# Two-layer conditioned trunk with attention, gated delta rule and feed-forward blocks

A Trainium2 kernel in Tile, and a series of changes to it. Each change is traced through the code, then its result is given.

The kernel runs two layers over 384 tokens held as eight [128, 384] residual tiles, with tokens in two streams of 128 and 256. Each layer normalises and modulates `x`, projects it with `mm3` (three float32r matmuls on high and low halves), and feeds branches that `merge` gates into `yacc`, followed by the output projection and a squared-ReLU feed-forward. TensorE writes PSUM banks from the pools tagged "c", "f", "g" and "o"; ScalarE and VectorE evacuate them, and weights arrive by DMA from the sync queue. The delta-rule branch handles three chunks and two directions, building masked decay matrices `E` from a PSUM bank `gr`. All semaphores and slot waits are generated from the recorded tile accesses, while the "chain" and "fill" streams set only priorities.

## The inputs

The reference program's inputs, by name, type and shape:

~~~text
x_prompt: float32 [1, 128, 1024]
x_sample: float32 [1, 256, 1024]
cache_a_k: float32 [1, 2, 128, 2, 64]
cache_a_v: float32 [1, 2, 128, 2, 64]
cache_b_ckv: float32 [1, 2, 128, 256]
cache_b_krope: float32 [1, 2, 128, 32]
state_c: float32 [1, 2, 2, 4, 128, 128]
c: float32 [1, 1024]
c_ctx: float32 [1024]
norm1_g: float32 [2, 1024]
norm2_g: float32 [2, 1024]
w_ada: float32 [2, 1024, 6144]
b_ada: float32 [2, 6144]
w_in: float32 [2, 1024, 6576]
a_sink: float32 [2, 8]
b_gq: float32 [2, 384]
b_w_uq: float32 [2, 384, 768]
b_gkv: float32 [2, 256]
b_w_ukv: float32 [2, 256, 1024]
c_conv_w: float32 [2, 3, 1536]
c_a_log: float32 [2, 2, 4]
c_dt_bias: float32 [2, 2, 4]
c_onorm_g: float32 [2, 128]
w_branch: float32 [2, 3, 512, 1024]
w_out: float32 [2, 1024, 1024]
w_ff1: float32 [2, 1024, 4096]
w_ff2: float32 [2, 4096, 1024]
final_g: float32 [1024]
~~~

## The kernel

This version passes the check below. Parts that the changes do not touch are left out, as marked.

~~~python
from contextlib import ExitStack, contextmanager
import numpy as np
import concourse.bass as bass
import concourse.tile as tile
from concourse import mybir
from concourse._compat import with_exitstack
F32 = mybir.dt.float32
F32R = mybir.dt.float32r
BF16 = mybir.dt.bfloat16
I32 = mybir.dt.int32
AF = mybir.ActivationFunctionType
ALU = mybir.AluOpType
PSUM = bass.MemoryType.PSUM
DRAM = bass.MemoryType.DRAM
P = 128
DM = 1024
KT = DM // P
T = 384
SEQ = 128
DEPTH = 2
EPS = 1e-6
NEG = -1e30
A_SCALE = 64.0 ** -0.5
B_SCALE = 96.0 ** -0.5
STREAMS = ((0, slice(0, 128)), (1, slice(128, 384)))
PARTS = ((4, 2), (2, 1), (2, 1))
ADV = (2, 1, 3, 1, 0, 1, 0, 1, 2, 1, 2, 3)
C_ID, C_ONE, C_M5, C_MA, C_RA, C_RB = 0, 128, 256, 512, 1280, 1792
C_BD = 2304
N_CONST = 2432
Q_N1, Q_N2, Q_ADA, Q_GQ, Q_GKV, Q_CW, Q_ON, Q_SINK, Q_AL, Q_DT, Q_FG = 0, 8, 16, 64, 67, 69, 105, 106, 114, 122, 130
N_PRM = 138
@with_exitstack
def trunk(ctx: ExitStack, tc: tile.TileContext, A, O):
    nc = tc.nc
    V, S, G, PE = nc.vector, nc.scalar, nc.gpsimd, nc.tensor
    count = [0]
    def mk(pool, shape, tag, dt=F32, bufs=None):
        count[0] += 1
        return pool.tile(list(shape), dt, name=f"{tag}_{count[0]}", tag=tag, bufs=bufs)
    def sbuf(name, bufs=1):
        return ctx.enter_context(tc.tile_pool(name=name, bufs=bufs))
    def area(es, name, side="left"):
        return es.enter_context(tc.tile_pool(name=name, bufs=1, side=side, reuse_waits="tile"))
    def psum(name, bufs):
        return ctx.enter_context(tc.tile_pool(name=name, bufs=bufs, space=PSUM))
    streams = {}
    def phase(k):
        for i, name in enumerate(("chain", "fill", "last")):
            streams[name] = k * 1000000 + i * 300000
        tc.cur_priority = k * 1000000 + 900000
    @contextmanager
    def stream(name):
        saved, tc.cur_priority = tc.cur_priority, streams[name]
        yield
        streams[name], tc.cur_priority = tc.cur_priority, saved
# ... lines 57 to 60 left out
    dp = ctx.enter_context(tc.tile_pool(name="scratch", bufs=2, space=DRAM))
# ... lines 62 to 65 left out
    def bank(pool=None, tag="c"):
        return mk(pc if pool is None else pool, [P, 512], tag)
    def twin():
        t = mk(pf, [P, 2, 512], "f")
        return [t[:, i, :] for i in range(2)]
# ... lines 71 to 91 left out
    def load_x(l, src):
        es = ExitStack()
        xp = area(es, f"resid{l}")
        x[:] = [mk(xp, [P, T], f"x{k}") for k in range(KT)]
        for k in range(KT):
            nc.sync.dma_start(x[k], src[k])
        return es
    def weights(srcs, pool=None):
        for src in srcs:
            n = src.shape[1]
            raw = mk(wp, [P, 1024], "raw", bufs=3) if pool is None else mk(pool, [P, 768], "braw", bufs=1)
            nc.sync.dma_start(raw[:, :n], src)
            if pool is None:
                hi = mk(wp, [P, 1024], "whi", F32R, bufs=3)
                lo = mk(wp, [P, 1024], "wlo", F32R, bufs=2)
            else:
                hi = mk(pool, [P, 768], "bhi", F32R, bufs=2)
                lo = mk(pool, [P, 768], "blo", F32R, bufs=2)
            split(raw[:, :n], hi[:, :n], lo[:, :n])
            yield hi[:, :n], lo[:, :n]
    def split(src, hi, lo):
        S.copy(hi, src)
        V.tensor_tensor(out=lo, in0=src, in1=hi.bitcast(F32), op=ALU.subtract)
    def mm3(ps, wh, wl, rh, rl, start, stop):
        PE.matmul(ps, lhsT=wh, rhs=rh, start=start, stop=False)
        PE.matmul(ps, lhsT=wh, rhs=rl, start=False, stop=False)
        PE.matmul(ps, lhsT=wl, rhs=rh, start=False, stop=stop)
    def mm(ps, lhsT, rhs, start=True, stop=True):
        return PE.matmul(ps, lhsT=lhsT, rhs=rhs, start=start, stop=stop)
    def rsqrt(src, n, scale):
        v = mk(sp, [P, 24], "rs_v")[:, :n]
        y = mk(sp, [P, 24], "rs_y")[:, :n]
        t = mk(sp, [P, 24], "rs_t")[:, :n]
        V.tensor_scalar(out=v, in0=src, scalar1=scale, scalar2=EPS, op0=ALU.mult, op1=ALU.add)
        V.tensor_scalar(out=y.bitcast(I32), in0=v.bitcast(I32), scalar1=-0.5, scalar2=float(0x5F3759DF),
                        op0=ALU.mult, op1=ALU.add)
        V.tensor_tensor(out=t, in0=y, in1=y, op=ALU.mult)
        V.tensor_tensor(out=t, in0=t, in1=v, op=ALU.mult)
        V.scalar_tensor_tensor(out=t, in0=t, scalar=-10.0 / 3.0, in1=t, op0=ALU.add, op1=ALU.mult)
        V.scalar_tensor_tensor(out=y, in0=t, scalar=5.0, in1=y, op0=ALU.add, op1=ALU.mult)
        V.scalar_tensor_tensor(out=t, in0=y, scalar=-0.5 * 0.375 ** 3, in1=y, op0=ALU.mult, op1=ALU.mult)
        V.tensor_tensor(out=t, in0=t, in1=v, op=ALU.mult)
        V.scalar_tensor_tensor(out=y, in0=t, scalar=1.5 * 0.375, in1=y, op0=ALU.add, op1=ALU.mult)
        return y
    def pieces(y, name=""):
        n = y.shape[1]
        b = [mk(sp, [P, 24], f"{name}piece{i}", BF16)[:, :n] for i in range(3)]
        rest = mk(sp, [P, 24], "rest")[:, :n]
        V.tensor_copy(b[0], y)
        V.tensor_tensor(out=rest, in0=y, in1=b[0], op=ALU.subtract)
        V.tensor_copy(b[1], rest)
        V.tensor_tensor(out=b[2], in0=rest, in1=b[1], op=ALU.subtract)
        return b
    def rows(y, j0, n):
        ps = bank()
        for j in range(n):
            PE.transpose(ps[:, j * P:(j + 1) * P], y[:, j0 + j:j0 + j + 1].to_broadcast([P, P]), ident)
        return ps[:, :n * P]
    def sums(ps, sq):
        for j in range(3):
            mm(ps[:, j:j + 1], sq[:, j * P:(j + 1) * P], ones1)
    def rstd_rows(sq, scale):
        ps = bank()
        sums(ps, sq)
        return rows(rsqrt(ps[:, 0:3], 3, scale), 0, 3)
    def squares(tiles):
        acc = mk(sp, [P, T], "sqacc", bufs=1)
        S.activation(acc, tiles[0], AF.Square)
        for i, t in enumerate(tiles[1:]):
            sq = mk(sp, [P, T], "tmp")
            S.activation(sq, t, AF.Square)
            V.tensor_tensor(out=acc, in0=acc, in1=sq, op=ALU.add)
        return acc
    def hidden():
        return mk(hp, [P, T + 2], "hh", F32R, bufs=KT), mk(hp, [P, T + 2], "hl", F32R, bufs=KT)
    def modulated(rb, gp, sh, sh0, ks=range(KT)):
        his, los = [], []
        for k in ks:
            t = mk(sp, [P, T], "tmp")
            hi, lo = hidden()
            for s, c in STREAMS:
                V.scalar_tensor_tensor(out=t[:, c], in0=x[k][:, c], scalar=gp[:, k, s:s + 1], in1=rb[:, c],
                                       op0=ALU.mult, op1=ALU.mult)
                S.activation(hi[:, c], t[:, c], AF.Identity, bias=sh[:, sh0 + k, s:s + 1], scale=1.0)
                V.scalar_tensor_tensor(out=lo[:, c], in0=t[:, c], scalar=sh[:, sh0 + k, s:s + 1],
                                       in1=hi[:, c].bitcast(F32), op0=ALU.add, op1=ALU.subtract)
            his.append(hi)
            los.append(lo)
        return his, los
    def scaled(gp, sh, sh0):
        his, los = [], []
        for k in range(KT):
            hi, lo = hidden()
            for s, c in STREAMS:
                S.activation(hi[:, c], x[k][:, c], AF.Copy, scale=gp[:, k, s:s + 1])
                V.scalar_tensor_tensor(out=lo[:, c], in0=x[k][:, c], scalar=gp[:, k, s:s + 1],
                                       in1=hi[:, c].bitcast(F32), op0=ALU.mult, op1=ALU.subtract)
            split(sh[:, sh0 + k, :], hi[:, T:], lo[:, T:])
            his.append(hi)
            los.append(lo)
        return his, los
    def rope(dst, src, cos, sin, flip, n=P):
        a = mk(sp, [P, 256], "rp_a", bufs=1)[:n]
        b = mk(sp, [P, 256], "rp_b", bufs=1)[:n]
        V.tensor_tensor(out=a, in0=src, in1=cos[:n], op=ALU.mult)
        V.stream_shuffle(b, src, [i ^ flip for i in range(32)])
        V.tensor_tensor(out=b, in0=b, in1=sin[:n], op=ALU.mult)
        V.tensor_tensor(out=dst, in0=a, in1=b, op=ALU.add)
    cs = mk(cp, [P, KT, 32], "cs")
    V.memset(cs, 0.0)
    cth = mk(cp, [P, KT, 2], "cth")
    S.activation(cth, cT, AF.Tanh, scale=0.5)
    V.scalar_tensor_tensor(out=cth, in0=cth, scalar=1.0, in1=cT, op0=ALU.add, op1=ALU.mult)
    V.tensor_scalar(out=cs[:, :, 0:2], in0=cth, scalar1=0.5, scalar2=None, op0=ALU.mult)
    mods = {}
    ada_pool = [None, "araw", 2]
    def modulation(l, r, ps):
        tr = mk(sp, [P, 512], "diag", bufs=1).rearrange("p (b i) -> p b i", b=16)
        V.transpose(out=tr.rearrange("p b i -> p (b i)"), in_=ps)
        m = mods[l, r] = mk(sp, [P, 16, 2], f"mod{r}")
        bias = prm[l][:, Q_ADA + 16 * r:Q_ADA + 16 * r + 16].unsqueeze(2).to_broadcast([P, 16, 2])
        V.tensor_tensor(out=m, in0=tr[:, :, 0:2], in1=bias, op=ALU.add)
    def ada(l, rounds):
        for r in rounds:
            ps = bank(pg, "g")
            for k in range(KT):
                raws = []
# ... lines 219 to 222 left out
                def block(half, g):
                    rv = raws[half].rearrange("p (b g i) -> p g b i", b=8, g=4)
                    return mm(ps[32 * g:32 * g + 32, half * 256:half * 256 + 256].rearrange("p (b i) -> p b i", b=8),
                              cs[:, k, :], rv[:, g], start=k == 0 and half == 1, stop=k == KT - 1 and half == 0)
# ... lines 227 to 255 left out
                        def block(s, g):
                            av = acc[:, s, :].rearrange("p (b g i) -> p g b i", b=4, g=4)
                            return mm(ps[32 * g:32 * g + 32, q * 128:q * 128 + 128].rearrange("p (b i) -> p b i", b=4),
                                      pick[:, s, :], av[:, g], start=q == 0 and s == 1, stop=q == 3 and s == 0)
# ... lines 260 to 268 left out
    def gain(m, b0, l, off, tag):
        g = mk(sp, [P, KT, 2], tag)
        V.scalar_tensor_tensor(out=g, in0=m[:, b0:b0 + KT, :], scalar=1.0,
                               in1=prm[l][:, off:off + KT].unsqueeze(2).to_broadcast([P, KT, 2]),
                               op0=ALU.add, op1=ALU.mult)
        return g
    def residual(k, ps, m, b0):
        for s, c in STREAMS:
            V.scalar_tensor_tensor(out=x[k][:, c], in0=ps[:, c], scalar=m[:, b0 + k, s:s + 1], in1=x[k][:, c],
                                   op0=ALU.mult, op1=ALU.add)
    early = []
    def lead():
# ... lines 281 to 303 left out
        def advance(k1):
            for i, (wh, wl) in enumerate(tiles):
                for k in range(at[i], k1):
                    mm3(early[i], wh[:, k, :], wl[:, k, :], hh[k][:, :T], hl[k][:, :T], k == 0, k == KT - 1)
                at[i] = k1
# ... lines 309 to 337 left out
        return hh, hl
    def attend(pool, q, k, vals, mask, scale, sink, oT):
        nm = mk(pool, [P, 6], "at_nm", bufs=2)
        den = mk(pool, [P, 6], "at_den", bufs=2)
        ps_ = {}
        for n in range(3):
            sts = twin()
            for half, st in enumerate(sts):
                nk = k(half, n).shape[1]
                mm(st[:, :nk], q(half, n), k(half, n))
            for half, st in enumerate(sts):
                u = 3 * half + n
                sm = ps_[half, n] = mk(pool, [P, T], "at_p", bufs=6)
                init = sink[:, half:half + 1] if sink is not None else 3.0e38
                V.tensor_tensor_reduce(out=sm[:, :nk], in0=st[:, :nk],
                                       in1=mask(n) if mask(n) is not None else zeros.to_broadcast([P, nk]),
                                       scale=-scale, scalar=init, op0=ALU.add, op1=ALU.min, accum_out=nm[:, u:u + 1])
                S.activation(sm[:, :nk], sm[:, :nk], AF.Exp, bias=nm[:, u:u + 1], scale=-1.0, accum_out=den[:, u:u + 1])
        if sink is not None:
            es = mk(pool, [P, 6], "at_es", bufs=2)
            V.tensor_tensor(out=es.rearrange("p (h n) -> p h n", h=2), in0=nm.rearrange("p (h n) -> p h n", h=2),
                            in1=sink.unsqueeze(2).to_broadcast([P, 2, 3]), op=ALU.subtract)
            S.activation(es, es, AF.Exp)
            V.tensor_tensor(out=den, in0=den, in1=es, op=ALU.add)
        V.reciprocal(out=den, in_=den)
        pTs = []
        for half in range(2):
            pT = mk(pool, [P, 7 * P], "at_pT", bufs=2)
            for n in range(3):
                w = ps_[half, n][:, :k(half, n).shape[1]]
                S.activation(w, w, AF.Copy, scale=den[:, 3 * half + n:3 * half + n + 1])
            parts = [(n, c) for c in range(3) for n in (1, 2)] + [(0, 0)]
            for i, pt in zip((0, 4), twin()):
                some = parts[i:i + 4]
                for j, (n, c) in enumerate(some):
                    PE.transpose(pt[:, j * P:(j + 1) * P], ps_[half, n][:, c * P:(c + 1) * P], ident)
                w = len(some) * P
                (V.tensor_copy if i else S.copy)(pT[:, i * P:i * P + w], pt[:, :w])
            pTs.append(pT)
        half = (slice(0, 64), slice(64, 128))
        first = mm(oT[half[1], 0:P], vals(0)[0][:, half[1]], pTs[1][:, 6 * P:])
        with tc.issue_after(first.ins):
            mm(oT[half[0], 0:P], vals(0)[0][:, half[0]], pTs[0][:, 6 * P:])
            for c in range(3):
                for h in (1, 0):
                    r = half[h]
                    mm(oT[r, P:T], vals(1)[c][:, r], pTs[h][:, 2 * c * P:2 * (c + 1) * P], start=c == 0, stop=c == 2)
    for l in range(DEPTH):
        pl = prm[l]
        phase(4 * l)
        if l == 0:
            xs = load_x(0, A["xT"])
            hh, hl = lead()
        else:
            rb = rstd_rows(squares(x), 1.0 / DM)
            mod0 = mods[l, 0]
            gp1 = gain(mod0, KT, l, Q_N1, "gp1")
            xh, xl = scaled(gp1, mod0, 0)
            pss = []
            banks = twin() + [mk(pg, [P, 512], "g")]
            for ps, w in zip(banks, weights([A["w_small"][l]] + [A["w_in"][l, 11 + i] for i in range(2)])):
                wh, wl = (t.rearrange("p (k c) -> p k c", k=KT) for t in w)
                M = wh.shape[2]
                ps = ps[:M, :T + 2]
                for k in range(KT):
                    mm3(ps, wh[:, k, :], wl[:, k, :], xh[k], xl[k], k == 0, k == KT - 1)
                pss.append(ps)
            hh, hl = modulated(rb, gp1, mod0, 0)
            rbs = mk(sp, [P, T], "sqacc", bufs=1)
            S.copy(rbs, rb)
            early += pss
        xd = A["xT"]
        if l > 0:
            xd = mk(dp, [KT, P, T], "xd")
            for k in range(KT):
                nc.sync.dma_start(xd[k], x[k])
        xs.close()
        mix = ExitStack()
        brp = area(mix, f"br{l}", "right")
        phase(4 * l + 1)
        branches = [[], [], []]
        def win(t0, n):
            return weights(A["w_in"][l, t] for t in range(t0, t0 + n))
        def project(ws, M=P, n=T):
            wh, wl = next(ws)
            wh, wl = (w.rearrange("p (k c) -> p k c", k=KT) for w in (wh, wl))
            ps = mk(pg, [P, 512], "g")
            for k in range(KT):
                mm3(ps[:M, :n], wh[:, k, :], wl[:, k, :], hh[k][:, :n], hl[k][:, :n], k == 0, k == KT - 1)
            return ps[:M, :n]
        def merge(j, more=None, steps=(0, 0)):
            brh, brl = [], []
            for t in branches[j]:
                brh.append(mk(yp, [P, T], "brh", F32R, bufs=4))
                brl.append(mk(yp, [P, T], "brl", F32R, bufs=4))
                split(t, brh[-1], brl[-1])
            wg = win(27 + 8 * j, 8)
            ws = weights(A["w_branch"][l, j, d] for d in range(KT // 2))
            for d in range(KT):
                th = mk(yp, [P, T], "gate", bufs=2)
                S.activation(th, project(wg), AF.Tanh, scale=0.5)
                if d % 2 == 0:
                    wu = [w.rearrange("p (t k c) -> p t k c", t=2, k=4) for w in next(ws)]
                wh, wl = (w[:, d % 2] for w in wu)
                ps = mk(pg, [P, 512], "g")
                for k in range(4):
                    mm3(ps[:, :T], wh[:, k, :], wl[:, k, :], brh[k], brl[k], k == 0, k == 3)
                out = yacc[d] if j == 0 else th
                V.scalar_tensor_tensor(out=out, in0=th, scalar=1.0, in1=ps[:, :T], op0=ALU.add, op1=ALU.mult)
                if j != 0:
                    V.tensor_tensor(out=yacc[d], in0=yacc[d], in1=th, op=ALU.add)
                for _ in range(steps[d % 2]):
                    next(more or iter(()), None)
        es = ExitStack()
        es.enter_context(stream("chain"))
        def normalised(t, ps):
            M = ps.shape[0]
            b = mk(sp, [P, 2], "eb")[:M]
            V.tensor_copy(b, ps[:, T:])
            V.tensor_tensor(out=t, in0=ps[:, :T], in1=rbs[:M], op=ALU.mult)
            for s, c in STREAMS:
                S.activation(t[:, c], t[:, c], AF.Identity, bias=b[:, s:s + 1], scale=1.0)
            return t
        ps, kab = early.pop(0), mk(sp, [48, T], "kab", bufs=1)
        if l == 0:
            S.copy(kab, ps)
        else:
            normalised(kab, ps)
        nc.sync.dma_start(O["krT"][l], kab[0:32, 0:128])
        if l == 0:
            nc.sync.dma_start(cst[:, C_M5:], A["const"][:, C_M5:])
            V.tensor_tensor(out=bd2, in0=cst[:, C_BD:C_BD + 64], in1=cst[:, C_BD + 64:C_BD + P], op=ALU.add)
            tri = mk(sp, [P, T], "tmp")[:, :2 * P]
            nc.sync.dma_start(tri, A["tri"])
            tri16 = mk(cp, [P, 2, P], "tri16", BF16)
            S.copy(tri16.rearrange("p d c -> p (d c)"), tri)
            bar = mk(cp, [P, 2, P], "bar", BF16)
            V.tensor_scalar(out=bar.rearrange("p d c -> p (d c)"), in0=tri, scalar1=-NEG, scalar2=NEG, op0=ALU.mult, op1=ALU.add)
        cc = ExitStack()
        ccp = area(cc, f"c{l}")
        flat = lambda t: t.rearrange("p h c -> p (h c)")
        def g4():
            return mk(ccp, [P, 4, P], "g", bufs=22)
        def blk():
            return mk(ccp, [P, 32, 32], "blk", bufs=3)
        def h4():
            return mk(ccp, [P, 4, 64], "h", bufs=7)
        S0 = [g4() for _ in range(2)]
        for d in range(2):
            nc.sync.dma_start(S0[d], A["stc"][l, d].rearrange("h k v -> k h v"))
        gt = bank()
        gv = gt[:, :3 * 48].rearrange("p (n c) -> p n c", n=3)
        for n in range(3):
            PE.transpose(gv[:, n, :], kab[:, n * P:(n + 1) * P], ident[:48, :48])
        z = mk(sp, [P, 3, 8], "z")
        V.tensor_tensor(out=z, in0=gv[:, :, 32:40], in1=pl[:, Q_DT:Q_DT + 8].unsqueeze(1).to_broadcast([P, 3, 8]), op=ALU.add)
        beta = mk(sp, [P, 3, 8], "beta")
        S.activation(beta, gv[:, :, 40:48], AF.Tanh, scale=0.5)
        V.tensor_scalar(out=beta, in0=beta, scalar1=0.5, scalar2=0.5, op0=ALU.mult, op1=ALU.add)
        nea = mk(sp, [P, 8], "nea")
        S.activation(nea, pl[:, Q_AL:Q_AL + 8], AF.Exp)
        ez = mk(sp, [P, 3, 8], "ez")
        S.activation(ez, z, AF.Abs)
        S.activation(ez, ez, AF.Exp, scale=-1.0)
        sa = mk(sp, [P, 3, 8], "sa")
        V.tensor_scalar(out=sa, in0=ez, scalar1=2.0, scalar2=None, op0=ALU.add)
# ... lines 504 to 514 left out
        g = mk(sp, [P, 3, 8], "gdec")
        V.scalar_tensor_tensor(out=g, in0=z, scalar=-1.0, in1=nea.unsqueeze(1).to_broadcast([P, 3, 8]),
                               op0=ALU.mult, op1=ALU.mult)
        g16 = pieces(g.rearrange("p n c -> p (n c)"), "g")
        gps = bank()
        gpv = gps[:, :24].rearrange("p (d n h) -> p d n h", d=2, n=3)
# ... lines 521 to 533 left out
        V.tensor_scalar(out=cw.rearrange("p a b -> p (a b)"), in0=pl[:, Q_CW:Q_CW + 36], scalar1=0.5, scalar2=None,
                        op0=ALU.mult)
        def conv_silu(ps, i, out=None):
            w = lambda t: cw[:, i, t:t + 1]
            y = flat(g4())[:, :T]
            S.activation(y, ps, AF.Copy, scale=w(1))
            for s, c in STREAMS:
                a, b = c.start, c.stop
                V.scalar_tensor_tensor(out=y[:, a + 1:b], in0=ps[:, a:b - 1], scalar=w(0), in1=y[:, a + 1:b],
                                       op0=ALU.mult, op1=ALU.add)
                V.scalar_tensor_tensor(out=y[:, a:b - 1], in0=ps[:, a + 1:b], scalar=w(2), in1=y[:, a:b - 1],
                                       op0=ALU.mult, op1=ALU.add)
            if out is None:
                out = flat(g4())[:, :T]
            S.activation(out, y, AF.Tanh)
            V.scalar_tensor_tensor(out=out, in0=out, scalar=1.0, in1=y, op0=ALU.add, op1=ALU.mult)
            return out
# ... lines 551 to 554 left out
        def beside():
# ... lines 556 to 573 left out
            for n in range(3):
                PE.transpose(pt[:, n * P:(n + 1) * P], vT[:, n * P:(n + 1) * P], ident)
            S.copy(vA.rearrange("p n c -> p (n c)"), pt[:, :T])
            yield
            wz = win(23, 4)
            def query():
                ps = project(ws)
                q = mk(abp, [P, T], "qA", bufs=2)
                S.copy(q[:, 0:128], ps[:, 0:128])
                rope(q[:, 128:384], ps[:, 128:384], cosA, sinA, 16)
                return q
            def attention(i, qa):
                oT = mk(po, [P, 512], "o")
                rows_ = (slice(0, 64), slice(64, 128))
                attend(atp, lambda half, n: qa[rows_[half], n * P:(n + 1) * P],
                       lambda half, n: kA[rows_[half], 0:128] if n == 0 else kA[rows_[half], 128:512],
                       lambda n: [vA[:, 0]] if n == 0 else [vA[:, 1], vA[:, 2], vAc],
                       lambda n: None if n == 0 else maskA[n - 1], A_SCALE, nsink[:, i::4], oT)
                t = mk(brp, [P, T], "br", bufs=4)
                S.copy(t, oT[:, :T])
                branches[0].append(t)
            def gate():
                ps = project(wz)
                zg = mk(brp, [P, T], "brz", bufs=4)
                branches[2].append(zg)
                S.activation(zg, ps, AF.Tanh, scale=0.5)
                V.tensor_scalar(out=zg, in0=zg, scalar1=0.5, scalar2=0.5, op0=ALU.mult, op1=ALU.add)
                V.scalar_tensor_tensor(out=zg, in0=zg, scalar=pl[:, Q_ON:Q_ON + 1], in1=ps, op0=ALU.mult, op1=ALU.mult)
# ... lines 602 to 607 left out
                yield
                gate()
                yield
                if i < 2:
                    qs.append(query())
                    yield
            for i in range(3):
                cq.append(mk(brp, [P, T], f"bq{i}"))
                S.copy(cq[i], project(ws))
                yield
            for i in range(2):
                ckv.append(mk(brp, [P, 512], f"bkv{i}"))
                nc.sync.dma_start(ckv[i][:, 384:512], A["cckvT"][l, i])
                S.copy(ckv[i][:, 0:T], project(ws))
                yield
        fill = beside()
        def advance(n):
            with stream("fill"):
                for _ in range(n):
                    next(fill, None)
        keys, queries = (mk(ccp, [P, 4, T], name, bufs=1) for name in ("keys", "queries"))
        done = [conv_silu(ps if l == 0 else normalised(flat(g4())[:, :T], ps), 4 + i, keys[:, i, :]) for i, ps in enumerate(early)]
        n_done = len(done)
        early.clear()
        ws = win(11 + n_done, 12 - n_done)
        inv = []
        for which, dst in enumerate((keys, queries)):
            ss = bank()
            for h in range(4):
                if which == 1 or h >= n_done:
                    conv_silu(project(ws), (4, 0)[which] + h, dst[:, h, :])
                sq = flat(g4())[:, :T]
                S.activation(sq, dst[:, h, :], AF.Square)
                advance(ADV[4 * which + h])
                for n in range(3):
                    mm(ss[:, 4 * n + h:4 * n + h + 1], sq[:, n * P:(n + 1) * P], ones1)
            v = mk(sp, [P, 12], f"ss{which}", bufs=1)
            V.tensor_copy(v, ss[:, 0:12])
            r = rsqrt(v, 12, 1.0)
            r2 = mk(sp, [P, 12], f"r2{which}", bufs=1)
            if which == 0:
                V.tensor_tensor(out=r2, in0=r, in1=r, op=ALU.mult)
                vin = mk(sp, [P, 12], "vin", bufs=1)
                V.scalar_tensor_tensor(out=vin, in0=v, scalar=EPS, in1=r, op0=ALU.add, op1=ALU.mult)
                V.tensor_tensor(out=beta.rearrange("p n (d h) -> p n d h", d=2), in0=beta.rearrange("p n (d h) -> p n d h", d=2),
                                in1=r2.rearrange("p (n h) -> p n h", n=3).unsqueeze(2).to_broadcast([P, 3, 2, 4]), op=ALU.mult)
            else:
                rq = mk(sp, [P, 12], "rq", bufs=1)
                V.tensor_scalar(out=rq, in0=r, scalar1=128.0 ** -0.5, scalar2=None, op0=ALU.mult)
                V.tensor_tensor(out=r2, in0=rq, in1=rq, op=ALU.mult)
            inv.append(r2)
        kT, qT = ([t[:, :, n * P:(n + 1) * P] for n in range(3)] for t in (keys, queries))
        vt = [g4() for _ in range(3)]
        for h in range(4):
            t = conv_silu(project(ws), 8 + h)
            pt = bank()
            for n in range(3):
                PE.transpose(pt[:, n * P:(n + 1) * P], t[:, n * P:(n + 1) * P], ident)
            for n in range(3):
                S.activation(vt[n][:, h, :], pt[:, n * P:(n + 1) * P], AF.Copy, scale=vin[:, 4 * n + h:4 * n + h + 1])
            advance(ADV[8 + h])
        es.close()
        advance(99)
        es.enter_context(stream("fill"))
        sa_.close()
        yp = area(mix, f"merge{l}", "right")
        yacc = [mk(yp, [P, T], f"y{d}") for d in range(KT)]
        merge(0)
        es.close()
        es.enter_context(stream("chain"))
        diag = blk()
        G.memset(diag[:, :, 24:32], 0.0)
        Mg, QK, qd, ekd, ge = {}, {}, {}, {}, {}
        for n in range(3):
            Es = []
            for d in range(2):
                gr = bank()
                for h in range(4):
                    j = 8 * n + 4 * d + h
                    for i in range(3):
                        mm(gr[:, h * P:(h + 1) * P], g16[i][:, j:j + 1].to_broadcast([P, P]), tri16[:, d, :],
                           start=h + i == 0, stop=h + i == 5)
                last = 127 if d == 0 else 0
                if n > 0:
                    er = qd[n, d] = g4()
                    S.activation(flat(er), gr, AF.Exp)
                    if (n, d) in ((1, 0), (2, 1)):
                        ge[d] = mk(sp, [P, 4, 1], "ge")
                        V.tensor_copy(ge[d], er[:, :, last:last + 1])
                    V.tensor_tensor(out=er, in0=qT[n], in1=er, op=ALU.mult)
                PE.matmul(gr, lhsT=ident16, rhs=bar[:, d:d + 1, :].to_broadcast([P, 4, P]), start=False, stop=True,
                          skip_group_check=True)
                E = g4()
                for h in range(4):
                    S.activation(E[:, h, :], gr[:, h * P:(h + 1) * P], AF.Exp, bias=ngc[:, d, n, h:h + 1])
                if n == 0 or (n, d) in ((1, 0), (2, 1)):
                    ekd[n, d] = mk(sp, [P, 4, 1], "ekd", bufs=4)
                    V.tensor_copy(ekd[n, d], E[:, :, last:last + 1])
                Es.append(E)
            kk = bank()
            for h in range(4):
                mm(kk[:, h * P:(h + 1) * P], kT[n][:, h, :], kT[n][:, h, :])
            for d in range(2):
                M = Mg[n, d] = g4()
# ... lines 712 to 715 left out
                for b in range(4):
                    rows_b = slice(32 * b, 32 * b + 32)
                    dst = diag[rows_b, :, 8 * n + 4 * d:8 * n + 4 * d + 4].rearrange("p c h -> p h c")
                    if d == 0:
                        G.tensor_copy(dst, M[rows_b, :, rows_b])
                    else:
                        V.transpose(out=dst, in_=M[rows_b, :, rows_b])
            for d in range(2):
# ... lines 724 to 726 left out
            for h in range(4):
                mm(kq_[:, h * P:(h + 1) * P], kT[n][:, h, :], qT[n][:, h, :])
            for d in range(2):
                V.tensor_tensor(out=flat(Es[d]), in0=kq_, in1=flat(Es[d]), op=ALU.mult)
                QK[n, d] = Es[d]
        Cb = blk()
        V.transpose(out=flat(Cb), in_=flat(diag))
        X = blk()
        G.memset(flat(X), 0.0)
        G.memset(flat(X)[:, 0:1024:33], 1.0)
        for j in range(31):
            r, w = 31 - j, j + 1
            tmp = flat(h4())[:, :r * w].rearrange("p (a b) -> p a b", a=r)
            V.tensor_tensor(out=tmp, in0=Cb[:, j + 1:, j:j + 1].to_broadcast([P, r, w]),
                            in1=X[:, j:j + 1, :w].to_broadcast([P, r, w]), op=ALU.mult)
            V.tensor_tensor(out=X[:, j + 1:, :w], in0=X[:, j + 1:, :w], in1=tmp, op=ALU.subtract)
        Xc = blk()
# ... lines 744 to 759 left out
        def pair():
            return [bank(), bank()]
# ... lines 762 to 774 left out
        def each(items, make):
            return [(make(it, h)[0], lambda it=it, h=h: make(it, h)[1]()) for h in range(4) for it in items]
        def p1(n, ps):
            return each([(d, b) for d in range(2) for b in range(2)],
                        lambda i, h: (i[1], lambda: mm(ps[i[1]][half[i[1]], at(i[0], h)], Mg[n, i[0]][half[i[1]], h, half[i[1]]],
                                                       X0T[n, i[0]][half[i[1]], h, :])))
        def p2(ns, pt):
            return each([(n, d) for n in ns for d in range(2)],
                        lambda i, h: (i[1], lambda: mm(pt[i[1]][half[i[1]], at(i[0] % 2, h)], X0[i][half[i[1]], h, :],
                                                       WT[i][half[i[1]], h, :])))
        def p3(n, ps):
            return each([(d, b) for d in range(2) for b in range(2)],
                        lambda i, h: (i[1], lambda: mm(ps[i[1]][half[i[1]], at(i[0], h)], WT[n, i[0]][half[i[1]], h, :],
                                                       X0[n, i[0]][half[i[1]], h, :])))
        def p4(ns, pt):
            return each([(n, d) for n in ns for d in range(2)],
                        lambda i, h: (i[1], lambda: mm(pt[i[1]][half[1 - i[1]], at(i[0] % 2, h)],
                                                       Mg[i][half[i[1]], h, half[1 - i[1]]], X1T[i][half[i[1]], h, :])))
        def p5(ns, pt):
            return each([(n, d) for n in ns for d in range(2)],
                        lambda i, h: (1 - i[1], lambda: mm(pt[1 - i[1]][half[i[1]], at(i[0] % 2, h)], W2[i][half[1 - i[1]], h, :],
                                                           Mg[i][half[1 - i[1]], h, half[1 - i[1]]])))
        def spread(n):
            for d in range(2):
                u0 = (2 * n + d) * 4
                for dst, c in ((X0T[n, d], (Xc, XcT)[d]), (X0[n, d], (XcT, Xc)[d])):
                    V.tensor_tensor(out=blocks(dst), in0=c[:, u0:u0 + 4, :].unsqueeze(2).to_broadcast([P, 4, 2, 32]),
                                    in1=bd2.rearrange("p (b c) -> p b c", b=2).unsqueeze(1).to_broadcast([P, 4, 2, 32]),
                                    op=ALU.mult)
        def e1(n, ps):
            for d in range(2):
                WT[n, d] = h4()
                for b, hs in enumerate(half):
                    (S.copy if b else V.tensor_copy)(flat2(WT[n, d][hs]), ps[b][hs, side(d)])
        def e2(n, pt):
            for d in range(2):
                X1T[n, d] = h4()
                V.tensor_tensor(out=X1T[n, d][half[d]], in0=X0T[n, d][half[d]], in1=heads(pt[d][half[d], side(n % 2)]), op=ALU.subtract)
        def e3(n, ps):
            for d in range(2):
                for b, hs in enumerate(half):
                    V.tensor_tensor(out=Mg[n, d][hs, :, hs], in0=X0[n, d][hs], in1=heads(ps[b][hs, side(d)]), op=ALU.subtract)
        def e4(n, pt):
            for d in range(2):
                W2[n, d] = h4()
                S.copy(flat2(W2[n, d][half[1 - d]]), pt[d][half[1 - d], side(n % 2)])
        def e5(n, pt):
            for d in range(2):
                V.tensor_scalar(out=Mg[n, d][half[d], :, half[1 - d]], in0=heads(pt[1 - d][half[d], side(n % 2)]), scalar1=-1.0,
                                scalar2=None, op0=ALU.mult)
                Xi[n, d] = Mg[n, d]
# ... lines 826 to 857 left out
        def new_values(n, d, r):
            ps = bank()
            for h in range(4):
                mm(ps[:, h * P:(h + 1) * P], Xi[n, d][:, h, :], r[:, h, :])
            v = g4()
            for h in range(4):
                S.activation(v[:, h, :], ps[:, h * P:(h + 1) * P], AF.Copy, scale=beta[:, n, 4 * d + h:4 * d + h + 1])
            return v
        def correct(n, d, st):
            ps = bank()
            for h in range(4):
                mm(ps[:, h * P:(h + 1) * P], kT[n][:, h, :], st[:, h, :])
            r = g4()
            for h in range(4):
                V.scalar_tensor_tensor(out=r[:, h, :], in0=ps[:, h * P:(h + 1) * P], scalar=negc[:, d, n, h:h + 1],
                                       in1=vt[n][:, h, :], op0=ALU.mult, op1=ALU.add)
            return r
        def turn(n):
            kp = bank()
            for h in range(4):
                PE.transpose(kp[:, h * P:(h + 1) * P], kT[n][:, h, :], ident)
            return kp
# ... lines 880 to 895 left out
        oss = bank(po, "o")
        def outputs(n, parts):
            ps = bank()
            for h in range(4):
                for i, (a, b) in enumerate(parts):
                    mm(ps[:, h * P:(h + 1) * P], a[:, h, :], b[:, h, :], start=i == 0, stop=i == len(parts) - 1)
            osb[n] = g4()
            S.copy(flat(osb[n]), ps)
            sq = g4()
            S.activation(flat(sq), ps, AF.Square)
            for h in range(4):
                mm(oss[:, 4 * n + h:4 * n + h + 1], sq[:, h, :], ones1)
# ... lines 908 to 1023 left out
        with tc.tile_pool(name=f"ada{l}", bufs=1, reuse_waits="tile") as pool:
            ada_pool[:] = pool, "araw", 4
            merge(1, more, (1, 2))
        phase(4 * l + 3)
        ws = weights(A["w_out"][l, d] for d in range(KT))
        yh, yl = [], []
        for d in range(KT):
            hi, lo = (t[:, :T] for t in hidden())
            S.activation(hi, yacc[d], AF.Copy, scale=0.5)
            V.scalar_tensor_tensor(out=lo, in0=yacc[d], scalar=0.5, in1=hi.bitcast(F32), op0=ALU.mult, op1=ALU.subtract)
            yh.append(hi)
# ... lines 1035 to 1038 left out
        for d in range(KT):
            wh, wl = (w.rearrange("p (k c) -> p k c", k=KT) for w in next(ws))
            ps = mk(pg, [P, 512], "g")
            for k in range(KT):
                mm3(ps[:, :T], wh[:, k, :], wl[:, k, :], yh[k], yl[k], k == 0, k == KT - 1)
# ... lines 1044 to 1048 left out
        rs2 = mk(fp, [P, T], "rs2")
        S.copy(rs2, rstd_rows(squares(x), 1.0 / DM))
        NF = 32
        more = ada_sums(l + 1, [0, 1, 2], fp) if l + 1 < DEPTH else iter(())
        ws = weights(A["w_ff1"][l, t] for t in range(NF))
        ah, al = [], []
        for t in range(NF):
# ... lines 1056 to 1059 left out
            V.tensor_tensor(out=a, in0=ps[:, :T], in1=rs2, op=ALU.mult)
            for s, c in STREAMS:
                S.activation(a[:, c], a[:, c], AF.Relu, bias=b[:, s:s + 1])
            S.activation(a, a, AF.Square)
            hi, lo = mk(fp, [P, T], "fh", F32R, bufs=NF), mk(fp, [P, T], "fl", F32R, bufs=NF)
            split(a, hi, lo)
            ah.append(hi)
            al.append(lo)
            for _ in range(2 if t % 4 == 3 else 1):
                next(more, None)
        ws = weights(A["w_ff2"][l, d, :, c * 1024:(c + 1) * 1024] for d in range(KT) for c in range(4))
        for d in range(KT):
            ps = mk(pg, [P, 512], "g")
            for c in range(4):
                wh, wl = (w.rearrange("p (k c) -> p k c", k=KT) for w in next(ws))
                for k in range(KT):
                    i = c * KT + k
                    mm3(ps[:, :T], wh[:, k, :], wl[:, k, :], ah[i], al[i], i == 0, i == NF - 1)
                next(more, None)
                next(more, None)
            residual(d, ps, mod2, KT)
        ff.close()
    ps = bank()
    sums(ps, squares(x))
    r = rsqrt(ps[:, 0:3], 3, 1.0 / DM)
    yp = area(xs, "final")
    turned = [[mk(pg, [P, 512], "g") for n in range(3)], [*twin(), mk(po, [P, 512], "o")]]
    for k in range(KT):
        t = mk(yp, [P, T], "xg", bufs=KT)
        S.activation(t, x[k], AF.Copy, scale=prm[0][:, Q_FG + k:Q_FG + k + 1])
        c = slice(k % 4 * P, k % 4 * P + P)
        for n in range(3):
            PE.transpose(turned[k // 4][n][:, c], t[:, n * P:(n + 1) * P], ident)
    for n in range(3):
        for half in range(2):
            t = mk(yp, [P, 512], "y", bufs=6)
            if half == 0:
                S.activation(t, turned[half][n], AF.Copy, scale=r[:, n:n + 1])
            else:
                V.tensor_scalar(out=t, in0=turned[half][n], scalar1=r[:, n:n + 1], scalar2=None, op0=ALU.mult)
            nc.sync.dma_start(O["y"][n * P:(n + 1) * P, half * 512:half * 512 + 512], t)
    xs.close()
def _constants():
    c = np.zeros((P, N_CONST), np.float32)
    i = np.arange(P)
# ... lines 1105 to 1113 left out
    tok = np.arange(256)
    row, col = tok // 64, tok % 64
    def table(r, off):
        half, quarter = r // 2, r // 4
        inv = np.power(np.float32(10000.0), -np.arange(quarter, dtype=np.float32) / np.float32(quarter)).astype(np.float32)
        d = i % r
        pos = np.where((d < half)[:, None], row[None, :], col[None, :]).astype(np.float32)
        ang = pos * inv[d % quarter][:, None]
        c[:, off:off + 256] = np.cos(ang)
        c[:, off + 256:off + 512] = np.sin(ang) * np.where(d % half < quarter, -1.0, 1.0)[:, None]
# ... lines 1124 to 1127 left out
def _tiles(w, kt):
    *lead, _, n = w.shape
    w = w.reshape(*lead, kt, P, n // P, P)
    r = len(lead)
    return np.ascontiguousarray(w.transpose(*range(r), r + 2, r + 1, r, r + 3)).reshape(*lead, n // P, P, kt * P)
def _layout(v):
    f = {k: np.asarray(a) for k, a in v.items()}
    D = DEPTH
# ... lines 1136 to 1177 left out
_OUTS = {"y": (T, DM), "akT": (DEPTH, P, P), "avT": (DEPTH, P, P), "ckvT": (DEPTH, 2, P, P), "krT": (DEPTH, 32, P),
         "stc": (DEPTH, 2, 4, P, P)}
def kernel(**inputs):
# ... lines 1181 to 1184 left out
    for name, a in _layout(inputs).items():
        arrays[f"in_{name}_dram"] = a
        A[name] = nc.dram_tensor(f"in_{name}_dram", a.shape, mybir.dt.from_np(a.dtype), kind="ExternalInput").ap()
    for name, shape in _OUTS.items():
        O[name] = nc.dram_tensor(f"out_{name}_dram", shape, F32, kind="ExternalOutput").ap()
# ... lines 1190 to 1201 left out
~~~

## The check

Each version is built for the chip and then run in the instruction-level simulator with its race detector on. The run must end, and the outputs must be finite and agree with the reference within bounds. A version can fail by a data race (a PSUM bank conflict among them), a semaphore race, a deadlock, NaN or inf, wrong values, a read of memory that it has not written, or a refusal by the build. The simulator fills memory that was never written with NaN and refuses most reads of bytes that still belong to an earlier tile. Tile gives a tile its slot at its first write; tiles of one tag take their slots in the order in which the code first writes them, while other ready work may be reordered; a deadlock over slots is found when the kernel is built.

## Change 1, to the kernel above

~~~diff
--- before.py
+++ after.py
@@ -683,10 +683,7 @@
             for d in range(2):
                 gr = bank()
                 for h in range(4):
-                    j = 8 * n + 4 * d + h
-                    for i in range(3):
-                        mm(gr[:, h * P:(h + 1) * P], g16[i][:, j:j + 1].to_broadcast([P, P]), tri16[:, d, :],
-                           start=h + i == 0, stop=h + i == 5)
+                    PE.transpose(gr[:, h * P:(h + 1) * P], gc[:, d, n, h:h + 1].to_broadcast([P, P]), ident)
                 last = 127 if d == 0 else 0
                 if n > 0:
                     er = qd[n, d] = g4()
~~~

For each chunk and direction, the change fills `gr` with four `PE.transpose` calls on broadcast columns of `gc`, instead of twelve matmuls of the `g16` pieces against `tri16`. Two things are to be checked: whether all four column blocks of `gr` still have their written-bits set when the `bar` matmul with `start=False` adds to them, and whether `gc[:, d, n, h]` holds the same directional cumulative decay that those matmuls summed.

`gr` is one 2 KiB bank, and the four `PE.transpose` calls write its blocks h = 0 to 3. They carry no group flags, so each is a whole group that opens with the start flag. The Trainium skill's PSUM page states that this flag clears the written-bits of the whole bank in the quadrants written, not the data. After h = 3 only columns 384 to 511 have bits set. The `bar` matmul covers 512 columns with `start=False`: it adds in block 3 and overwrites blocks 0 to 2.

The transposed broadcast puts token c's `gc` value in column c of every row, the layout of the `tri16` matmuls, under the d, n, h that `ngc` uses. This place is in order.

The next reader is `S.activation(E[:, h, :], gr[:, h * P:(h + 1) * P], AF.Exp, bias=ngc[:, d, n, h:h + 1])`. An unmasked entry of blocks 0 to 2 now holds only the 0 of `bar`. The exponent is the row's negated cumulative decay with no column term to cancel it, and past about 88.7 the fp32 Exp is inf.

Verdict: it produces NaN or inf.

Result: the version produced NaN or inf.

~~~text
NonfiniteError: dt.float32@c_452_2386_set+256:[[512, 128], [1, 128]]_acted has 2145 nonfinite elements, 13.092041015625%
~~~

## Change 2, to the kernel above

~~~diff
--- before.py
+++ after.py
@@ -394,11 +394,10 @@
             gp1 = gain(mod0, KT, l, Q_N1, "gp1")
             xh, xl = scaled(gp1, mod0, 0)
             pss = []
-            banks = twin() + [mk(pg, [P, 512], "g")]
-            for ps, w in zip(banks, weights([A["w_small"][l]] + [A["w_in"][l, 11 + i] for i in range(2)])):
+            for w in weights([A["w_small"][l], A["w_in"][l, 11]]):
                 wh, wl = (t.rearrange("p (k c) -> p k c", k=KT) for t in w)
                 M = wh.shape[2]
-                ps = ps[:M, :T + 2]
+                ps = mk(pg, [P, 512], "g")[:M, :T + 2]
                 for k in range(KT):
                     mm3(ps, wh[:, k, :], wl[:, k, :], xh[k], xl[k], k == 0, k == KT - 1)
                 pss.append(ps)
@@ -683,10 +682,8 @@
             for d in range(2):
                 gr = bank()
                 for h in range(4):
-                    j = 8 * n + 4 * d + h
-                    for i in range(3):
-                        mm(gr[:, h * P:(h + 1) * P], g16[i][:, j:j + 1].to_broadcast([P, P]), tri16[:, d, :],
-                           start=h + i == 0, stop=h + i == 5)
+                    PE.matmul(gr[:, h * P:(h + 1) * P], lhsT=gc[:, d, n, h:h + 1].to_broadcast([P, P]), rhs=ident, start=h == 0,
+                              stop=h == 3, is_transpose=True)
                 last = 127 if d == 0 else 0
                 if n > 0:
                     er = qd[n, d] = g4()
~~~

The change fills `gr` with transpose-mode matmuls of `gc` flagged as one group, and computes two early projections in the second layer, both in `pg`, instead of three. Two things are to be checked: whether the written-bits of every block of `gr` are set when the `bar` matmul accumulates, and whether both `"g"` tiles held through `early` are read and released before later `project` calls need their slots.

`start=h == 0` puts the start flag on one transpose only. It clears the bank's bits once, writes block 0 and sets its bits. The transposes for h = 1, 2, 3 find clear bits, overwrite and set them; the Trainium skill's PSUM page records that an fp32 transpose sets the bits of its outputs. The Exp into `er` only reads, which changes no bit. All 512 columns are marked when `bar` arrives, so the mask is added in four blocks.

In layer 1 the two "g" tiles hold `w_small` and `w_in` tile 11. `normalised(kab, ps)` reads the first, and `normalised(flat(g4())[:, :T], ps)` in the `done` list reads the second. Both precede `conv_silu(project(ws), ...)` in the code and need nothing a later `project` produces, so a later "g" tile that needs one of their slots waits for reads that do not depend on it.

In layer 1 `n_done` is 1, and `win(11 + n_done, 12 - n_done)` yields tiles 12 to 22. Three keys, four queries and four values consume those eleven.

Verdict: it passes the check.

Result: the version passed the check.

## Change 3, to the kernel above

~~~diff
--- before.py
+++ after.py
@@ -147,12 +147,13 @@
         for j in range(n):
             PE.transpose(ps[:, j * P:(j + 1) * P], y[:, j0 + j:j0 + j + 1].to_broadcast([P, P]), ident)
         return ps[:, :n * P]
-    def sums(ps, sq):
-        for j in range(3):
-            mm(ps[:, j:j + 1], sq[:, j * P:(j + 1) * P], ones1)
-    def rstd_rows(sq, scale):
+    def sums(ps, col, parts, n):
+        for j in range(n):
+            for i, sq in enumerate(parts):
+                mm(ps[:, col + j:col + j + 1], sq[:, j * P:(j + 1) * P], ones1, i == 0, i == len(parts) - 1)
+    def rstd_rows(parts, scale):
         ps = bank()
-        sums(ps, sq)
+        sums(ps, 0, parts, 3)
         return rows(rsqrt(ps[:, 0:3], 3, scale), 0, 3)
     def squares(tiles):
         acc = mk(sp, [P, T], "sqacc", bufs=1)
@@ -160,8 +161,9 @@
         for i, t in enumerate(tiles[1:]):
             sq = mk(sp, [P, T], "tmp")
             S.activation(sq, t, AF.Square)
-            V.tensor_tensor(out=acc, in0=acc, in1=sq, op=ALU.add)
-        return acc
+            if i < len(tiles) - 2:
+                V.tensor_tensor(out=acc, in0=acc, in1=sq, op=ALU.add)
+        return acc, sq
     def hidden():
         return mk(hp, [P, T + 2], "hh", F32R, bufs=KT), mk(hp, [P, T + 2], "hl", F32R, bufs=KT)
     def modulated(rb, gp, sh, sh0, ks=range(KT)):
@@ -394,18 +396,24 @@
             gp1 = gain(mod0, KT, l, Q_N1, "gp1")
             xh, xl = scaled(gp1, mod0, 0)
             pss = []
-            banks = twin() + [mk(pg, [P, 512], "g")]
-            for ps, w in zip(banks, weights([A["w_small"][l]] + [A["w_in"][l, 11 + i] for i in range(2)])):
+            for w in weights([A["w_small"][l], A["w_in"][l, 11]]):
                 wh, wl = (t.rearrange("p (k c) -> p k c", k=KT) for t in w)
                 M = wh.shape[2]
-                ps = ps[:M, :T + 2]
+                ps = mk(pg, [P, 512], "g")[:M, :T + 2]
                 for k in range(KT):
                     mm3(ps, wh[:, k, :], wl[:, k, :], xh[k], xl[k], k == 0, k == KT - 1)
                 pss.append(ps)
             hh, hl = modulated(rb, gp1, mod0, 0)
-            rbs = mk(sp, [P, T], "sqacc", bufs=1)
-            S.copy(rbs, rb)
-            early += pss
+            for i, ps in enumerate(pss):
+                M = ps.shape[0]
+                t = mk(sp, [48, T], "kab", bufs=1) if i == 0 else mk(sp, [P, T], "sqacc", bufs=1)
+                b = mk(sp, [P, 2], "eb")[:M]
+                V.tensor_copy(b, ps[:, T:])
+                S.copy(t, ps[:, :T])
+                V.tensor_tensor(out=t, in0=t, in1=rb[:M], op=ALU.mult)
+                for s, c in STREAMS:
+                    S.activation(t[:, c], t[:, c], AF.Identity, bias=b[:, s:s + 1], scale=1.0)
+                early.append(t)
         xd = A["xT"]
         if l > 0:
             xd = mk(dp, [KT, P, T], "xd")
@@ -450,19 +458,10 @@
                     next(more or iter(()), None)
         es = ExitStack()
         es.enter_context(stream("chain"))
-        def normalised(t, ps):
-            M = ps.shape[0]
-            b = mk(sp, [P, 2], "eb")[:M]
-            V.tensor_copy(b, ps[:, T:])
-            V.tensor_tensor(out=t, in0=ps[:, :T], in1=rbs[:M], op=ALU.mult)
-            for s, c in STREAMS:
-                S.activation(t[:, c], t[:, c], AF.Identity, bias=b[:, s:s + 1], scale=1.0)
-            return t
-        ps, kab = early.pop(0), mk(sp, [48, T], "kab", bufs=1)
+        kab = early.pop(0)
         if l == 0:
+            ps, kab = kab, mk(sp, [48, T], "kab", bufs=1)
             S.copy(kab, ps)
-        else:
-            normalised(kab, ps)
         nc.sync.dma_start(O["krT"][l], kab[0:32, 0:128])
         if l == 0:
             nc.sync.dma_start(cst[:, C_M5:], A["const"][:, C_M5:])
@@ -626,7 +625,7 @@
                 for _ in range(n):
                     next(fill, None)
         keys, queries = (mk(ccp, [P, 4, T], name, bufs=1) for name in ("keys", "queries"))
-        done = [conv_silu(ps if l == 0 else normalised(flat(g4())[:, :T], ps), 4 + i, keys[:, i, :]) for i, ps in enumerate(early)]
+        done = [conv_silu(ps, 4 + i, keys[:, i, :]) for i, ps in enumerate(early)]
         n_done = len(done)
         early.clear()
         ws = win(11 + n_done, 12 - n_done)
@@ -1080,7 +1079,7 @@
             residual(d, ps, mod2, KT)
         ff.close()
     ps = bank()
-    sums(ps, squares(x))
+    sums(ps, 0, squares(x), 3)
     r = rsqrt(ps[:, 0:3], 3, 1.0 / DM)
     yp = area(xs, "final")
     turned = [[mk(pg, [P, 512], "g") for n in range(3)], [*twin(), mk(po, [P, 512], "o")]]
~~~

The change sums squares from two tiles by matmul accumulation, and normalises two early projections into SBUF straight away instead of keeping three in PSUM. Two things are to be checked: whether each column's accumulation in `sums` finishes before the next `start` clears the bank's written-bits, and whether the single `kab` and `sqacc` slots are free when the normalised tiles are written and stay theirs until last read.

`sums` handles column j completely before j + 1: `acc` with start, then `sq` with stop. In `squares` the add runs only while `i < len(tiles) - 2`, so with eight tiles `acc` holds tiles 0 to 6 and `sq` tile 7, each counted once. Writes to one bank of one tile are kept in code order, so the second matmul finds its bit set and adds. The start of column j + 1 clears bits but not data, and nothing adds to column j again.

Layer 0's `kab` held that slot; its readers, among them the `krT` DMA and the transposes into `gv`, belong to layer 0's code. Layer 1's tile has the same readers, and no third `kab` follows.

The `sqacc` slot was held by `acc`, whose last readers are the start matmuls that `rb` is computed from. The normalised tile takes it, and `conv_silu` in `done` reads it. A later `squares` call must wait for those reads, which need nothing from that call. The multiply by `rb[:M]` has one PSUM input.

Verdict: it passes the check.

Result: the version passed the check.

## Change 4, on top of change 2

~~~diff
--- before.py
+++ after.py
@@ -394,10 +394,11 @@
             gp1 = gain(mod0, KT, l, Q_N1, "gp1")
             xh, xl = scaled(gp1, mod0, 0)
             pss = []
-            for w in weights([A["w_small"][l], A["w_in"][l, 11]]):
+            banks = twin() + [mk(pg, [P, 512], "g")]
+            for ps, w in zip(banks, weights([A["w_small"][l]] + [A["w_in"][l, 11 + i] for i in range(2)])):
                 wh, wl = (t.rearrange("p (k c) -> p k c", k=KT) for t in w)
                 M = wh.shape[2]
-                ps = mk(pg, [P, 512], "g")[:M, :T + 2]
+                ps = ps[:M, :T + 2]
                 for k in range(KT):
                     mm3(ps, wh[:, k, :], wl[:, k, :], xh[k], xl[k], k == 0, k == KT - 1)
                 pss.append(ps)
~~~

The change restores three early projections in the second layer, two in the banks of `twin()` and one in `pg`, and keeps the transpose-mode fill of `gr`. Two things are to be checked: whether the `"f"` and `"g"` tiles held through `early` are released before `attend` and `project` need those slots, and whether `n_done`, `win` and the `h >= n_done` test agree on which projections are already done.

`twin()` returns the two banks of one "f" tile. In layer 1 half 0 takes `w_small`, half 1 takes `w_in` tile 11, and the "g" tile takes tile 12. Half 0 is last read by `normalised(kab, ps)`; half 1 and the "g" tile are last read by `normalised(flat(g4())[:, :T], ps)` in the `done` list. These reads need `rbs` and `g4` slots, of which there are 22. `attend` asks for its "f" tile in `sts = twin()`, first reached through `fill`, and `advance(ADV[4 * which + h])` first steps that after `done`. The first `conv_silu(project(ws), ...)` also follows `done`. Later tiles therefore wait on reads that depend on none of them.

After `early.pop(0)` two entries remain. They fill `keys[:, 0, :]` and `keys[:, 1, :]` with the weights `cw[:, 4]` and `cw[:, 5]`, and `n_done` becomes 2. `win(11 + n_done, 12 - n_done)` yields tiles 13 to 22. `h >= n_done` leaves two key projections, and four queries and four values follow: ten calls for ten tiles.

Verdict: it passes the check.

Result: the version passed the check.
